# A change to a kernel

A Trainium2 kernel in raw Bass. Each change is traced through the code before it is run; then its result is given, and at the end why.

## The inputs

From the reference program:

~~~python
D_MODEL = 1024
BATCH = 1
SEQ = 512
DEPTH = 1
N_HEADS = 8
N_KV_HEADS = 2
HEAD_DIM = 64
GQA_GROUP = N_HEADS // N_KV_HEADS
ATTN_DIM = N_HEADS * HEAD_DIM
KV_DIM = N_KV_HEADS * HEAD_DIM
WINDOW = 128
ATTN_BLOCK = 128
ROT_DIM = HEAD_DIM // 4
ROPE_THETA = 500000.0
CONV_DIM = D_MODEL // 2
CONV_WIDTH = 3
SPLIT_SIZES = (ATTN_DIM, KV_DIM, KV_DIM, CONV_DIM, CONV_DIM, CONV_DIM, D_MODEL, D_MODEL)
PROJ_WIDTH = sum(SPLIT_SIZES)
SPLIT_POINTS = tuple(int(v) for v in np.cumsum(SPLIT_SIZES)[:-1])
N_GROUPS = 4
EXPERTS_PER_GROUP = 8
N_EXPERTS = N_GROUPS * EXPERTS_PER_GROUP
TOP_K = 2
D_FF_EXPERT = D_MODEL // 4
MOE_BLOCK = 128
NORM_EPS = 1e-6
MASK_VALUE = -1e30
DEPTH_2 = 2
ROPE_DIM = HEAD_DIM // 4
Q_BLOCK = 128
D_FF = 4 * D_MODEL
A_HEADS = 8
A_NOPE = HEAD_DIM - ROPE_DIM
A_KV_RANK = 256
IDX_HEADS = 8
IDX_DIM = 64
TOPK_MAX = 256
B_HEADS = 8
C_HEADS = 16
C_KV_GROUPS = 2
C_HPG = C_HEADS // C_KV_GROUPS
CMP_LEN = 32
CMP_STRIDE = 16
CMP_HIDDEN = 2 * HEAD_DIM
def setup_inputs(seed=0):
    out = dict(first_inputs(seed))
    for name, value in second_inputs(seed + 1).items():
        if name != "x":
            out[name + "_2"] = value
    return out
def setup_inputs(seed=0):
    import zlib
    import numpy as np
    out = dict(_drawn_inputs(seed))
    spreads = {}
    factors = {'q_norm_g': 6.533,
     'k_norm_g': 6.849,
     'attn_sink': 8.0,
     'b_router_group': 7.468,
     'b_router_expert': 4.617,
     'attn_norm_2': 3.842,
     'a_kv_norm_2': 8.0,
     'a_kidx_norm_2': 6.146,
     'c_b_gate_2': 18.426,
     'c_pe_k_2': 134.875,
     'c_pe_v_2': 188.552,
     'final_norm_2': 22.824,
     'mlp_norm_2': 4.717}
    for name, (base, spread) in spreads.items():
        noise = np.random.default_rng([zlib.crc32(name.encode()), seed]).standard_normal(out[name].shape)
        drawn = base * np.exp(spread * noise) if base else spread * noise
        out[name] = __import__('jax').numpy.asarray(drawn.astype(out[name].dtype))
    for name, factor in factors.items():
        out[name] = (out[name] * factor).astype(out[name].dtype)
    return out
~~~

## The kernel

This version passes the check below. Parts that the changes do not touch are left out, as marked.

~~~python
import concourse.bass as bass
from concourse import mybir
from concourse.alu_op_type import AluOpType as ALU
from contextlib import ExitStack
import numpy as np
F32 = mybir.dt.float32
F32R = mybir.dt.float32r
I32 = mybir.dt.int32
ACT = mybir.ActivationFunctionType
X = mybir.AxisListType.X
P = 128
T = 512
NT = T // P
D = 1024
KD = D // P
HD = 64
ROT = 8
EPS = 1e-6
NEG = -1e30
SCALE = HD ** -0.5
E = 32
G = 4
# ... lines 23 to 28 stand in the diff
F = 4096
NF = F // P
N_CMP = 31
CMP_LEN, CMP_STRIDE = 32, 16
CMP_TURN, CMP_FIRST, CMP_SECOND = 6, 16, 40
QUAD, WIDE = 4, 66
KEEP = 128
RING = 3
BIG = 18952
SLOT = 4096
# ... lines 39 to 84 left out
def mlp_steps():
    steps, job = [], 0
    order = [("up", 0)]
    for e in range(1, EIGHTHS):
        order += [("up", e), ("down", e - 1)]
    for kind, e in order + [("down", EIGHTHS - 1)]:
        steps.append((kind, e, job))
        job += UP_JOBS if kind == "up" else DOWN_JOBS
# ... lines 93 to 95 left out
JOBS, WIDTH = {}, {}
_at = 0
for _n, _w in (("vec", 1),
               ("norm0", KD), ("kv", NT), ("q", 2 * NT), ("cc", 4), ("cx", 4), ("cb", 4), ("ga", KD),
               ("gc0", 4), ("turn_q", 6), ("gc1", 4), ("turn_o0", 4), ("merge", 2 * KD), ("wo", 3 * NT), ("tail1", NT + KD),
               ("ranks", 1), ("table", 1), ("moe", 5 * PAIRS),
# ... lines 102 to 107 left out
    JOBS[_n], WIDTH[_n] = _at, _w
    _at += _w
TAIL = {"wo": 1, "ao": 3, "mlp0": 4, "no": 5}
SPLIT_NORMS = (3, 4, 5)
def job(stage, i):
    n = i - WIDTH[stage]
    return JOBS[stage] + i if n < 0 else JOBS[f"tail{TAIL[stage]}"] + (0, 1, 2, 5)[n]
# ... lines 115 to 120 left out
def split_pieces():
    pieces = []
    def stage(chunk, k, cuts, name, first, per):
        for n, (c0, c1) in enumerate(cuts):
            pieces.append((chunk, k, c0, c1, job(name, first + per * (n + 1) - 1), start))
# ... lines 126 to 132 left out
    for n in range(4):
        for c, chunk in enumerate(("cp", "ap")):
            pieces.append((chunk, 4, 2 * P * n, 2 * P * (n + 1), job("merge", 4 * n + 2 + c), start))
    start = len(pieces)
    for c in range(2):
        stage(f"wo{c}", KD, halves, "wo", 2 * NT * c, NT)
# ... lines 139 to 141 left out
    for l, name in enumerate(("ao", "no")):
# ... lines 143 to 145 left out
        for kind, e, first in MLP_STEPS:
            if kind == "up":
                stage(f"up{l}{e}", KD, halves, f"mlp{l}", first, 2)
            else:
                stage(f"down{l}{e}", UP_JOBS, ((0, 512), (512, 1024)), f"mlp{l}", first, NT)
# ... lines 151 to 176 left out
def moe_job(b, what):
    return MOE_JOBS[what, b]
def weight_plan(w):
# ... lines 180 to 184 left out
    def whole(name, src, last=None):
# ... lines 186 to 207 left out
    def mlp(l):
        down = kview(w["mlp_w2_2"][l])
# ... lines 210 to 225 left out
def build(nc, w, out):
    ctx = ExitStack()
    with ctx:
# ... lines 229 to 236 left out
        def sem(name):
            return ctx.enter_context(nc.semaphore(name))
# ... lines 239 to 241 left out
        hT = sb("hT", [P, KD, T])
        tok = sb("tok", [P, NT, D])
        ring = sb("ring", [P, RING, SLOT])
        big = sb("big", [P, BIG])
        scr = sb("scr", [P, 7, T])
# ... lines 247 to 254 left out
        psS = [ctx.enter_context(nc.psum_tensor(f"psS{i}", [P, 512], F32)) for i in range(2)]
# ... lines 256 to 264 left out
        earlier = cst("before")
# ... lines 266 to 285 left out
        merged_whole = tok.rearrange("p t d -> p (t d)").rearrange("p (m n) -> p m n", m=KD)
        moe_parts = (("logit", 144), ("w1", 512), ("w2", 512), ("w3", 512), ("oh1", 128), ("oh2", 128), ("asg", 128),
                    ("rank", 128), ("cnt", 32), ("spill", 32), ("incl", 32), ("obase", 32), ("s", 256), ("xg", 2048),
                    ("xT", 2048), ("sg", 512), ("hid", 512), ("hidT", 512), ("y", 2048), ("picked", NT * D), ("down", 4096))
        a2 = carve(moe_parts)
        a3_parts = (("bv", NT * 8 * WIDE), ("bqT", 2048), ("bkT", 2048), ("aqT", 2048), ("kiT", 512), ("krT", 512),
                    ("ckvT", 1024), ("wb", 64), ("sel", 1152), ("kh", 2048), ("vh", NT * 8 * WIDE),
                    ("ncum", 512), ("sp", 96))
        a3 = carve(a3_parts)
        a4 = carve((("keys", 4096), ("part", 1024), ("win", 3072), ("queries", 4096), ("kv", NT * 776), ("gate", 192),
                    ("kc", 64), ("vcBD", 256), ("hid", 512), ("cmpst", 64), ("cmpout", 512)))
        hT_hi = over("hT_hi", [P, KD, T], "hT", 0)
# ... lines 298 to 300 left out
        hid_hi = [over(f"hid_hi{i}", [P, UP_JOBS, T], *at) for i, at in enumerate((("tok", 0), ("big", 12288)))]
        hid_lo = [over(f"hid_lo{i}", [P, UP_JOBS, T], *at) for i, at in enumerate((("tok", 2048), ("big", 14336)))]
        a1_gc = sum(n for _, n in a1_parts[:-1])
        hT_hi_early = over("hT_hi_early", [P, KD, T], "big", a1_gc)
        hT_lo_early = over("hT_lo_early", [P, KD, T], "tok", 0)
        conv_hi, conv_lo = (over(name, [P, 4, T], "hT", at) for name, at in (("conv_hi", 0), ("conv_lo", 4 * T)))
        attn_hi = over("attn_hi", [P, 4, T], "big", 0)
        attn_lo = over("attn_lo", [P, 4, T], "scr", 0)
# ... lines 309 to 314 left out
        nsa_q = [over("nsa_q0", [P, 8, T], "hT", 0), over("nsa_q1", [P, 8, T], "big", 8192)]
# ... lines 316 to 321 left out
        ring_lo = [over(f"ring_lo{i}", [P, SLOT], "ring", SLOT * i) for i in range(RING)]
        q_w_hi = [over(f"q_w_hi{i}", [P, 2048], "big", a1_gc - 4096 + 2048 * i) for i in range(2)]
        early_hi = [over(f"early_hi{i}", [P, KD * P], *at) for i, at in enumerate((("scr", 5 * T), ("big", BIG - KD * P)))]
# ... lines 325 to 328 left out
        proj_ready = sem("proj_ready")
# ... lines 330 to 368 left out
        rows_stored = sem("rows_stored")
        gathered = [sem(f"gathered{i}") for i in range(2)]
        gu_ready = sem("gu_ready")
        gu_taken = sem("gu_taken")
# ... lines 373 to 375 left out
        spill_arrived = sem("spill_arrived")
# ... lines 377 to 381 left out
        spill_part = sem("spill_part")
        spill_hidden = sem("spill_hidden")
# ... lines 384 to 388 left out
        picked = [sem(f"picked{i}") for i in range(NT)]
# ... lines 390 to 398 left out
        stored = sem("stored")
        second_in_hi = sem("second_in_hi")
        second_in_lo = sem("second_in_lo")
        conv_in_hi = sem("conv_in_hi")
        conv_in_lo = sem("conv_in_lo")
        attn_in_hi = sem("attn_in_hi")
        attn_in_lo = sem("attn_in_lo")
# ... lines 406 to 413 stand in the diff
        cmp_zeroed = sem("cmp_zeroed")
        dve_chain = sem("dve_chain")
        act_chain = sem("act_chain")
        block = ctx.enter_context(nc.Block())
        items, groups, ending = [], [], {}
        def tok_part(t, h):
            return tok[:, t, h * HD:(h + QUAD) * HD].rearrange("p (j d) -> p j d", d=HD)
        def close_group(**what):
# ... lines 422 to 430 left out
            groups.append(dict(kind=kind, first=first, end=len(items), quad=quads + 1, part=parts + 1, add=adds + 1,
                               **what))
        band, causal = cst("band"), cst("causal")
        for g in range(2):
            for t in range(NT):
                lo, hi = max(0, t - 1), min(NT - 1, t + 1)
                n = (hi - lo + 1) * P
                for j in range(4):
                    items.append(dict(kind="band", head=4 * g + j, t=t, n=n, blocks=list(range(lo, hi + 1)),
                                      mask=band[:, (lo - t + 1) * P:(lo - t + 1) * P + n],
                                      scores=[(band_q[:, 4 * g + j, t * P:(t + 1) * P],
                                               band_k[:, g, part, lo * P:lo * P + n]) for part in range(2)],
# ... lines 443 to 460 left out
        for h in range(8):
# ... lines 462 to 468 left out
            close_group(to=tok[:, :, (8 + h) * HD:(9 + h) * HD], adds=False)
        for h in range(8):
# ... lines 471 to 477 left out
            close_group(to=tok[:, :, h * HD:(h + 1) * HD], adds=False)
# ... lines 479 to 485 left out
        part_out = a4["part"][:, 0:QUAD * HD].rearrange("p (j d) -> p j d", d=HD)
# ... lines 487 to 493 left out
        def pair_group(c, g, branch, t):
            n = (t + 1) * P
            for j in range(4 * c, 4 * c + 4):
                items.append(dict(kind="pair", head=8 * g + j, t=t, n=n, blocks=list(range(t + 1)), mask=cmask(t),
                                  scores=[(query(j, g)[:, t * P:(t + 1) * P], nsa_k[:, branch, g, part, 0:n])
                                          for part in range(2)],
# ... lines 500 to 505 left out
        def cmp_group(c, t):
# ... lines 507 to 509 left out
            heads = tok[:, t, :].rearrange("p (g j d) -> p g j d", g=2, d=HD)[:, :, 4 * c:4 * c + 4, :]
# ... lines 511 to 520 left out
        S, PR, PT = ([scr[:, i, :] for i in at] for at in ((0, 1), (2, 3, 4), (5, 6)))
# ... lines 522 to 531 left out
        xg = a2["xg"].rearrange("p (b n) -> p b n", b=2)
        xT = a2["xT"].rearrange("p (b k n) -> p b k n", b=2, k=KD)
        hot_row = a2["xg"][:, 0:2 * NT * P].rearrange("p (c n) -> p c n", c=2 * NT)
        hot_block = a2["xT"][:, 0:2 * NT * NB].rearrange("p (c n) -> p c n", c=2 * NT)
        sg = a2["sg"].rearrange("p (b n) -> p b n", b=2)
        ehid = a2["hid"].rearrange("p (b n) -> p b n", b=2)
        ehidT = a2["hidT"].rearrange("p (b n) -> p b n", b=2)
        ey = a2["y"].rearrange("p (b n) -> p b n", b=2)
        at_oh = sum(n for _, n in moe_parts[:[k for k, _ in moe_parts].index("oh1")])
        at = sum(n for _, n in moe_parts[:[k for k, _ in moe_parts].index("xg")])
        rows_of = [a2["picked"].rearrange("p (t n) -> p t n", t=NT),
                   big[:, at:at + NT * D].rearrange("p (t n) -> p t n", t=NT)]
        krd = scr[:, 2, :].rearrange("p (t n) -> p t n", t=NT)
        kid = scr[:, 3, :].rearrange("p (t n) -> p t n", t=NT)
        wuk = a3["aqT"][:, 0:1024].rearrange("p (m h d) -> p m h d", m=2, h=8)
        asg = a2["asg"].rearrange("p (t n) -> p t n", t=NT)
        gexp, pexp = a2["w1"][:, 32:48], a2["s"][:, 24:28]
        sp_terms = a3["sp"][:, 64:96].rearrange("p (t n) -> p t n", t=NT)
        def sp_part(k):
            return a3["sp"][:, 32 * k:32 * k + 32]
# ... lines 552 to 586 left out
        in_ring = [n for n in names if n != "experts"]
        slot_of = {n: i % RING for i, n in enumerate(in_ring)}
        gu_slot = [experts_at % RING, (experts_at + 1) % RING]
        dn_slot = (experts_at + 2) % RING
        arrived_at, total = {}, [0] * RING
        for name, pieces, _ in plan:
            if name != "experts":
                total[slot_of[name]] += 16 * len(pieces)
# ... lines 595 to 604 stand in the diff
                return proj_ready, JOBS[name] + int(n) + 1
            if last:
                return proj_ready, job(*last) + 1
            return weight_lo, max(n for n, piece in enumerate(SPLIT) if piece[0] == name) + 1
        def product(eng, n, i=0):
            eng.wait_ge(proj_ready, i * 10 + (n + 1))
        def copied(eng, n, i=0):
            eng.wait_ge(proj_evacuated[n % 2], i * 5 + (n // 2 + 1))
# ... lines 613 to 617 left out
        def raw_piece(c):
            name, k, c0, c1, _, _ = SPLIT[c]
            words = [pieces[0][1] for n, pieces, _ in plan if n == name][0]
            return slot(name)[:, 0:words].rearrange("p (k n) -> p k n", k=k)[:, :, c0:c1]
        def part(parts, c):
# ... lines 623 to 636 left out
        def piece_used(eng, c):
            if c >= SPLIT[c][5] + 2:
                product(eng, SPLIT[c - 2][4])
        def turned_whole(t, half):
            return scr[:, (2 * t + half) % 6, :].rearrange("p (k n) -> p k n", k=4)
        def shifted(n, dst, copy, eng):
            product(eng, n)
            copy(dst[0:HD, :], bank(n)[0:HD, :])
            copy(dst[HD:P, 0:T - 1], bank(n)[HD:P, 1:T]).then_inc(proj_evacuated[n % 2], 1)
        def spilled(eng):
            eng.wait_ge(slots_ready, 2)
            return eng.value_load(spill_expert[0:1, 0:1], min_val=0, max_val=SPILL)
        @block.sync
        def _(sp):
# ... lines 651 to 695 stand in the diff
                    experts()
                    sp.wait_ge(picked[NT - 1], 32)
                    continue
                s = slot_of[name]
                if s in held:
                    sp.wait_ge(*held[s])
                for piece in pieces:
                    first, words, width, c0, c1, src = piece
                    dst = ring[:, s, first:first + words].rearrange("p (k n) -> p k n", n=width)[:, :, c0:c1]
                    sp.dma_start(dst, src).then_inc(w_arrived[s], 16)
                held[s] = last_use(name, last)
            for t in range(NT):
                sp.wait_ge(final_ready, t + 1)
                sp.dma_start(out[0][t * P:(t + 1) * P, :], tok[:, t, :]).then_inc(stored, 16)
            sp.wait_ge(stored, NT * 16)
        @block.gpsimd
        def _(pool):
            def split_weight(c):
                piece_used(pool, c)
                pool.wait_ge(weight_hi, c + 1)
                nc.gpsimd.tensor_tensor(part(w_lo, c), raw_piece(c), part(w_hi, c).bitcast(F32), ALU.subtract)\
# ... lines 717 to 722 left out
            product(pool, JOBS["gc1"] + 3)
# ... lines 724 to 733 left out
            pool.wait_ge(rows_stored, 16)
            for b in range(PAIRS):
                if b >= 2:
                    product(pool, moe_job(b - 2, "turn") + 1)
                pool.indirect_dma_start(xg[:, b % 2, :], None, rows_dram[:, :],
                                        bass.IndirectOffsetOnAxis(ap=slot_token[:, b:b + 1], axis=0))\
                    .then_inc(gathered[b % 2], 16)
            def fetch(outputs):
                for p in range(2):
                    pool.wait_ge(y_written[p], 16 * (PAIRS // 2))
                for t in range(NT):
                    for k in range(2):
                        c = k * NT + t
                        pool.indirect_dma_start(rows_of[k][:, t, :], None, outputs,
                                                bass.IndirectOffsetOnAxis(ap=yrow[:, c:c + 1], axis=0))\
                            .then_inc(picked[t], 16)
            with pool.If(spilled(pool) > 0):
                for j in range(SPILL):
                    pool.wait_ge(spill_free, j + 1)
                    pool.indirect_dma_start(xg[:, 0, :], None, rows_dram[:, :],
                                            bass.IndirectOffsetOnAxis(ap=slot_token[:, PAIRS + j:PAIRS + j + 1], axis=0))\
# ... lines 755 to 757 left out
            with pool.Else():
                fetch(y_dram[0:PAIRS * P, :])
            pool.wait_ge(combined, NT)
            nc.gpsimd.memset(wuk.rearrange("p m h d -> p (m h d)"), 0.0).then_inc(latent_zeroed, 1)
            nc.gpsimd.memset(scr[:, 2, :], 0.0).then_inc(latent_zeroed, 1)
# ... lines 763 to 772 left out
            product(pool, JOBS["bv"] + 2 * NT - 1)
# ... lines 774 to 787 left out
            product(pool, job("nq", WIDTH["nq"] - 1))
# ... lines 789 to 794 left out
        def _(pe):
# ... lines 796 to 802 left out
            def turn(n, sources, i=0):
# ... lines 804 to 807 left out
                ins.then_inc(proj_ready, 1)
            def token_major(stage, name, width, first=0, before_norm=None):
                need(name)
                s = slot(name)
                for t in range(NT):
                    o = begin(job(stage, first + t))
                    for k in range(KD):
                        ins = pe.matmul(o[:, 0:width], hT[:, k, t * P:(t + 1) * P], s[:, k * width:(k + 1) * width],
                                        start=(k == 0), stop=(k == KD - 1))
                    ins.then_inc(proj_ready, 1)
                    if before_norm:
                        tail(before_norm, t)
            def feature_major(first, name, some=range(4)):
                need(name)
                s = slot(name)
                for m in some:
# ... lines 824 to 827 left out
                    ins.then_inc(proj_ready, 1)
# ... lines 829 to 905 left out
            def turn_twice(n, sources):
# ... lines 907 to 912 left out
                ins.then_inc(proj_ready, 1)
            def split_product(n, width, terms):
# ... lines 915 to 920 left out
                ins.then_inc(proj_ready, 1)
            def piece(c):
                pe.wait_ge(weight_lo, c + 1)
                pe.wait_ge(weight_hi, c + 1)
                return part(w_hi, c), part(w_lo, c)
            def split_token_major(stage, chunk, first, low, before_norm=None, high=hT_hi):
                for half in range(2):
                    c = SPLIT_AT[chunk] + half
                    wh, wl = piece(c)
                    for t in range(NT):
                        split_product(job(stage, first + NT * half + t), wh.shape[2],
# ... lines 932 to 940 left out
            def out_projection(n, name):
                for k in range(KD):
                    turn(JOBS[f"turn_o{n}"] + k, [tok[:, t, k * P:(k + 1) * P] for t in range(NT)])
# ... lines 944 to 948 left out
            def mlp(l):
                stage = f"mlp{l}"
                for kind, e, first in MLP_STEPS:
                    for half in range(2):
                        wh, wl = piece(SPLIT_AT[f"{kind}{l}{e}"] + half)
                        if kind == "up":
                            for f in range(2):
                                split_product(job(stage, first + 2 * half + f), T,
                                              [(wh[:, k, f * P:(f + 1) * P], wl[:, k, f * P:(f + 1) * P],
                                                hT_hi[:, k, :], hT_lo[:, k, :]) for k in range(KD)])
                        else:
                            pe.wait_ge(hidden_lo, l * NF + (e + 1) * UP_JOBS)
                            pe.wait_ge(hidden_hi, l * NF + (e + 1) * UP_JOBS)
                            for t in range(NT):
                                split_product(job(stage, first + NT * half + t), 512,
# ... lines 964 to 993 left out
            for c in range(4):
                turn(JOBS["turn_o0"] + c, [tok[:, t, c * P:(c + 1) * P] for t in range(NT)])
# ... lines 996 to 1001 left out
            for m in range(KD):
                for c, (high, low) in enumerate(((conv_hi, conv_lo), (attn_hi, attn_lo))):
                    wh, wl = piece(SPLIT_AT["cp"] + 2 * (m // 2) + c)
                    cols = slice(m % 2 * P, (m % 2 + 1) * P)
                    split_product(JOBS["merge"] + 2 * m + c, T, [(wh[:, k, cols], wl[:, k, cols], high[:, k, :], low[:, k, :])
# ... lines 1007 to 1009 left out
            split_token_major("wo", "wo0", 0, merged_lo, high=merged_hi)
            split_token_major("wo", "wo1", 2 * NT, merged_lo, TAIL["wo"], merged_hi)
# ... lines 1012 to 1022 left out
            ins.then_inc(proj_ready, 1)
# ... lines 1024 to 1028 left out
            ins.then_inc(proj_ready, 1)
            def turn_rows(b):
                p = b % 2
                pe.wait_ge(gathered[p], (b // 2 + 1) * 16)
                for c in range(2):
                    turn(moe_job(b, "turn") + c, [xg[:, p, (4 * c + k) * P:(4 * c + k + 1) * P] for k in range(4)])
            def hidden(b):
                pe.wait_ge(gu_taken, b + 1)
                turn(moe_job(b, "hidden"), [ehid[:, b % 2, k * P:(k + 1) * P] for k in range(2)])
# ... lines 1038 to 1057 stand in the diff
                    pe.wait_ge(gu_taken, b - 1)
                for k in range(KD):
                    if k == KD // 2 and b + 1 < PAIRS:
                        turn_rows(b + 1)
# ... lines 1062 to 1068 stand in the diff
            turn_rows(0)
            for b in range(PAIRS):
                expert_pair(b)
            hidden(PAIRS - 1)
            down(PAIRS - 1)
            def spill_block(j):
                pe.wait_ge(spill_gathered, j * 16)
                for c in range(2):
                    for k in range(4):
                        ins = pe.transpose(psT[c][:, k * P:(k + 1) * P], xg[:, 0, (4 * c + k) * P:(4 * c + k + 1) * P], ident)
                ins.then_inc(spill_turned, 1)
# ... lines 1080 to 1086 stand in the diff
                for k in range(2):
                    ins = pe.transpose(psS[1][:, k * P:(k + 1) * P], ehid[:, 0, k * P:(k + 1) * P], ident)
                ins.then_inc(spill_hidden_turned, 1)
                pe.wait_ge(spill_hidden_copied, j)
# ... lines 1091 to 1097 stand in the diff
            with pe.If(spilled(pe) > 0):
                product(pe, moe_job(PAIRS - 1, "down") + 1)
                pe.nop().then_inc(spill_free, 1)
                with pe.Fori(1, SPILL + 1) as j:
                    spill_block(j)
            norm(2)
            normed_in(2)
            token_major("ax", "ax", 352)
# ... lines 1106 to 1116 left out
            for j in range(4):
# ... lines 1118 to 1121 left out
                ins.then_inc(proj_ready, 1)
            for t in range(NT):
# ... lines 1124 to 1126 left out
                ins.then_inc(proj_ready, 1)
            for j in range(4):
                turn(JOBS["turn_qi"] + j, [tok[:, t, 512 + j * P:512 + (j + 1) * P] for t in range(NT)])
# ... lines 1130 to 1133 left out
            ins.then_inc(proj_ready, 1)
            copied_all(pe, "turn_qi", 4)
            for t in range(1, NT):
                for h in range(8):
                    n, r = JOBS["index"] + 8 * (t - 1) + h, 64 * (h % 2)
                    pe.matmul(begin(n)[:, 0:(t + 1) * P], qiT[r:r + 64, h // 2, t * P:(t + 1) * P],
                              kiT[r:r + 64, 0:(t + 1) * P], start=True, stop=True).then_inc(proj_ready, 1)
            feature_major(JOBS["bq"], "bq")
            for j in range(4):
                turn(JOBS["turn_aq"] + j, [tok[:, t, j * P:(j + 1) * P] for t in range(NT)])
# ... lines 1144 to 1162 left out
            def queries(j):
                turn(JOBS["turn_nq"] + j, [tok[:, t, j * P:(j + 1) * P] for t in range(NT)])
# ... lines 1165 to 1169 left out
            def compress(step):
# ... lines 1171 to 1178 left out
                elif step == CMP_FIRST:
                    copied_all(pe, "cmp", 5)
                    for s, kind in enumerate("kv"):
# ... lines 1182 to 1188 left out
                        ins.then_inc(proj_ready, 1)
                elif step == CMP_SECOND:
# ... lines 1191 to 1197 left out
                    ins.then_inc(proj_ready, 1)
# ... lines 1199 to 1203 left out
                    ins.then_inc(proj_ready, 1)
# ... lines 1205 to 1213 left out
        def _(act):
# ... lines 1215 to 1224 left out
            def norm_tile(n, t):
# ... lines 1226 to 1234 left out
                A(tok[:, t, :], x[:, t, :], ACT.Square, accum_out=ss[:, c]).then_inc(sumsq_ready, 1)
# ... lines 1236 to 1249 left out
            def norm(n):
# ... lines 1251 to 1257 left out
                if n == 1:
                    act.wait_ge(normed, NT * 2)
                    act.dma_start(rows_dram.rearrange("(t p) d -> p t d", p=P), tok[:, :, :]).then_inc(rows_stored, 16)
# ... lines 1261 to 1286 left out
            def split_weight(c):
# ... lines 1288 to 1290 left out
                A(part(w_hi, c), raw_piece(c), ACT.Copy).then_inc(weight_hi, 1)
# ... lines 1292 to 1323 left out
            for dst, src in loads:
                act.dma_start(dst, src).then_inc(const_loaded, 16)
# ... lines 1326 to 1329 left out
            for dst, src in later_loads:
                act.dma_start(dst, src).then_inc(params_loaded, 16)
# ... lines 1332 to 1335 left out
            for k in range(KD):
                A(hT_hi_early[:, k, :], hT[:, k, :], ACT.Copy).then_inc(early_in_hi, 1)
# ... lines 1338 to 1405 left out
            def hidden_out(b):
# ... lines 1407 to 1410 left out
                A(ehidT[:, b % 2, :], bank(n)[:, 0:F_E], ACT.Copy).then_inc(proj_evacuated[n % 2], 1)
# ... lines 1412 to 1424 left out
            def expert_pair(b):
# ... lines 1426 to 1430 left out
                act.wait_ge(gu_ready, b + 1)
                if b >= 2:
                    act.wait_ge(gu_taken, b - 1)
                A(sg[:, p, :], psS[p][:, 0:F_E], ACT.Sigmoid).then_inc(silu_ready, 1)
                if b:
                    outputs(b - 1)
            def spill_block(j):
                act.wait_ge(spill_gu, j)
                A(sg[:, 0, :], psS[0][:, 0:F_E], ACT.Sigmoid).then_inc(spill_silu, 1)
                act.wait_ge(spill_hidden_turned, j)
                A(ehidT[:, 0, :], psS[1][:, 0:F_E], ACT.Copy).then_inc(spill_hidden_copied, 1)
# ... lines 1442 to 1445 left out
                act.dma_start(y_dram[bass.ds(j * P + (PAIRS - 1) * P, P), :], ey[:, 0, :]).then_inc(spill_written, 16)
# ... lines 1447 to 1453 left out
            with act.If(spilled(act) > 0):
                act.wait_ge(y_written[0], 16 * (PAIRS // 2))
# ... lines 1456 to 1460 left out
            for k in range(KD):
                A(second_hi[:, k, :], hT[:, k, :], ACT.Copy).then_inc(second_in_hi, 1)
# ... lines 1463 to 1588 left out
        def _(dve):
# ... lines 1590 to 1594 left out
            def tt(o, a, b, op):
                return nc.vector.tensor_tensor(o, a, b, op)
# ... lines 1597 to 1647 left out
            def rope(view, heads, temps, signal=None):
# ... lines 1649 to 1661 left out
                else:
                    tt(x2, t3, t4, ALU.add).then_inc(signal, 1)
# ... lines 1664 to 1719 left out
            def weigh(g):
                group, f = groups[g], quad_factor(g)
                if group["kind"] in ("band", "pair"):
                    dve.wait_ge(factor_part, group["part"])
# ... lines 1724 to 1797 left out
            for k in range(KD):
                dve.wait_ge(early_in_hi, k + 1)
                tt(hT_lo_early[:, k, :], hT[:, k, :], hT_hi_early[:, k, :].bitcast(F32), ALU.subtract).then_inc(early_in_lo, 1)
# ... lines 1801 to 1863 left out
            for m in range(KD):
# ... lines 1865 to 1868 left out
                for c in range(2):
                    copied(dve, JOBS["merge"] + 2 * m + c)
# ... lines 1871 to 1874 left out
            for c in range(3):
                for t in range(NT):
                    add_to_x("wo", NT * c + t, t, 256 * c, 256 * (c + 1))
            norm(1, lambda t: add_to_x("wo", 3 * NT + t, t, 768, 1024))
            logit = a2["logit"].rearrange("p (t n) -> p t n", t=NT)
            dve.wait_ge(logits_ready, NT)
            link(tt(logit, psS[0][:, 0:NT * 36].rearrange("p (t n) -> p t n", t=NT),
# ... lines 1882 to 1892 left out
            def s4(k):
                return a2["s"][:, 4 * k:4 * k + 4]
            where, gbest, best1, best2, den, pick = (s4(k) for k in range(6))
            g16 = a2["w1"][:, 0:16].rearrange("p (t n) -> p t n", t=NT)
            hot_g = a2["w1"][:, 16:32].rearrange("p (t n) -> p t n", t=NT)
            work = a2["w2"][:, 0:128].rearrange("p (t n) -> p t n", t=NT)
            inside = a2["w3"][:, 0:128].rearrange("p (t n) -> p t n", t=NT)
            oh = [a2[k].rearrange("p (t n) -> p t n", t=NT) for k in ("oh1", "oh2")]
# ... lines 1901 to 1917 left out
            steps = a2["s"][:, 160:160 + KD - 1]
            link(ts(steps, iota[:, 0:KD - 1], 65.0, float(ROWS), ALU.add, ALU.mult))
            link(nc.vector.memset(a2["w2"][:, 160:192], 1.0))
            n = JOBS["ranks"]
            o = evac_to(n)
            rank = a2["rank"].rearrange("p (t n) -> p t n", t=NT)
            cnt, spill, incl, obase = a2["cnt"], a2["spill"], a2["incl"], a2["obase"]
            nc.vector.tensor_copy(a2["rank"], o[:, 0:P])
            nc.vector.tensor_copy(cnt, o[:, P:P + E]).then_inc(proj_evacuated[n % 2], 1)
            copied(dve, n)
            def over(dst, src, count, op):
                each_step = a2["w3"][:, 256:256 + count * (KD - 1)].rearrange("p (c n) -> p c n", c=count)
                link(tt(each_step, src.unsqueeze(2).broadcast_to([P, count, KD - 1]),
# ... lines 1931 to 1933 left out
            link(nc.vector.tensor_tensor_scan(incl, a2["w2"][:, 160:192], spill, 0.0, ALU.mult, ALU.add))
            link(tt(obase, incl, spill, ALU.subtract))
            link(ts(obase, obase, float(PAIRS - 1), None, ALU.add))
            rk, ek, ob, q, tmp, blk, row, upper = (a2["s"][:, 32 + 8 * j:40 + 8 * j] for j in range(8))
            shape = [P, 2, NT, E]
            both = big[:, at_oh:at_oh + 2 * NT * E].rearrange("p (k t n) -> p k t n", k=2, t=NT)
            work4 = a2["w3"][:, 0:256].rearrange("p (k t n) -> p k t n", k=2, t=NT)
            work8 = a2["w3"][:, 0:256].rearrange("p (c n) -> p c n", n=E)
# ... lines 1942 to 1950 left out
            link(ts(upper, ek, float(PAIRS), None, ALU.is_ge))
            link(nc.vector.scalar_tensor_tensor(out=ek, in0=upper, scalar=-float(PAIRS), in1=ek, op0=ALU.mult, op1=ALU.add))
# ... lines 1953 to 1973 left out
            which, number = a2["s"][:, 176:176 + SPILL], a2["s"][:, 192:192 + SPILL]
            reach = a2["w3"][:, 0:SPILL * E].rearrange("p (j n) -> p j n", j=SPILL)
# ... lines 1976 to 1982 left out
            gain2 = row_gain
            def turned_rows(b):
                n = moe_job(b, "turn")
                if b >= 2:
                    dve.wait_ge(gu_ready, b - 1)
                for half in range(2):
                    product(dve, n + half)
# ... lines 1990 to 2004 stand in the diff
            def spill_block(j):
                dve.wait_ge(spill_turned, j)
                for half in range(2):
                    ins = tt(xT[:, 0, 4 * half:4 * half + 4, :], psT[half][:, :].rearrange("p (k n) -> p k n", k=4),
# ... lines 2009 to 2017 stand in the diff
            def combine(t):
                dve.wait_ge(picked[t], 32)
                for k in range(2):
                    ins = nc.vector.scalar_tensor_tensor(out=x[:, t, :], in0=rows_of[k][:, t, :], scalar=g12[:, k, t:t + 1],
                                                         in1=x[:, t, :], op0=ALU.mult, op1=ALU.add)
                    if k == 0:
                        link(ins)
                ins.then_inc(combined, 1)
            norm(2, combine)
            for k in range(KD):
                dve.wait_ge(second_in_hi, k + 1)
                tt(second_lo[:, k, :], hT[:, k, :], second_hi[:, k, :].bitcast(F32), ALU.subtract).then_inc(second_in_lo, 1)
            copied_all(dve, "ax", NT)
            sq = scr[:, 4:6, :].rearrange("p a n -> p (a n)")
            temps = scr.rearrange("p a n -> p (a n)")[:, 0:1024]
# ... lines 2033 to 2053 left out
            for half in range(2):
                for t in range(NT):
                    n = JOBS["aq"] + NT * half + t
                    ts(tok[:, t, 256 * half:256 * (half + 1)], evac_to(n)[:, 0:256], SCALE).then_inc(proj_evacuated[n % 2], 1)
            copied_all(dve, "ai", 2 * NT)
            rope(tok[:, :, 512:1024].rearrange("p t (h d) -> p t h d", d=HD), 8, temps)
            copied_all(dve, "aq", 2 * NT)
            rope(tok[:, :, 0:512].rearrange("p t (h d) -> p t h d", d=HD), 8, temps)
# ... lines 2062 to 2093 left out
            temps = scr.rearrange("p a n -> p (a n)")
# ... lines 2095 to 2098 left out
            for c in range(4):
                for t in range(NT):
                    n = JOBS["nq"] + NT * c + t
                    ts(tok[:, t, :].rearrange("p (j g d) -> p j g d", g=2, d=HD)[:, 4 * (c % 2):4 * (c % 2) + 4, c // 2, :],
                       evac_to(n)[:, 0:256].rearrange("p (j d) -> p j d", d=HD), SCALE).then_inc(proj_evacuated[n % 2], 1)
                if c % 2 == 1:
                    copied_all(dve, "nq", NT * (c + 1))
                    dve.wait_ge(heads_ready, 3 + c // 2)
                    rope(tok.rearrange("p t (j g d) -> p t j g d", g=2, d=HD)[:, :, :, c // 2, :], 8, temps, heads_ready)
# ... lines 2108 to 2183 left out
~~~

## The check

Each version is built for the chip and then run in the instruction-level simulator with its race detector on. The run must end, and the outputs must be finite and agree with the reference within bounds. A version can fail by a data race, a semaphore race, a deadlock, NaN or inf, wrong values, a read of memory that it has not written, or a refusal by the build. The simulator fills memory that was never written with NaN and refuses most reads of bytes that still belong to an earlier tile.

## Change 1, to the kernel above

~~~diff
--- before.py
+++ after.py
@@ -23,6 +23,7 @@
 EG = E // G
 F_E = 256
 PAIRS = E // 2
+UNITS = 5
 ROWS = P // 2
 SPILL = 15
 NB = PAIRS + SPILL
@@ -406,8 +407,8 @@
         merged = sem("merged")
         merged_in_hi = sem("merged_in_hi")
         merged_in_lo = sem("merged_in_lo")
-        gu_arrived = [sem(f"gu_arrived{i}") for i in range(2)]
-        dn_arrived = [sem(f"dn_arrived{i}") for i in range(2)]
+        gu_arrived = [sem(f"gu_arrived{i}") for i in range(UNITS)]
+        dn_arrived = [sem(f"dn_arrived{i}") for i in range(UNITS)]
         hidden_part = sem("hidden_part")
         latent_zeroed = sem("latent_zeroed")
         latent_weights = sem("latent_weights")
@@ -595,10 +596,12 @@
                 arrived_at[name] = total[slot_of[name]]
         def slot(name):
             return ring[:, slot_of[name], :]
-        gu_words = [[ring[:, i, :] for i in gu_slot], [hT.rearrange("p k n -> p (k n)"), a2["picked"]]]
-        dn_words = [[words[:, p * 2048:(p + 1) * 2048] for p in range(2)] for words in (ring[:, dn_slot, :], a2["down"])]
-        gu = [[words.rearrange("p (h k n) -> p k h n", h=2, k=KD) for words in half] for half in gu_words]
-        dn = [[words.rearrange("p (k n) -> p k n", k=2) for words in half] for half in dn_words]
+        gu_words = [ring[:, gu_slot[0], :], ring[:, gu_slot[1], :], a2["picked"], hT.rearrange("p k n -> p (k n)"),
+                    tok.rearrange("p t d -> p (t d)")]
+        dn_words = [scr[:, 0:4, :].rearrange("p a n -> p (a n)"), ring[:, dn_slot, 0:2048], ring[:, dn_slot, 2048:4096],
+                    a2["down"][:, 0:2048], a2["down"][:, 2048:4096]]
+        gu = [words.rearrange("p (h k n) -> p k h n", h=2, k=KD) for words in gu_words]
+        dn = [words.rearrange("p (k n) -> p k n", k=2) for words in dn_words]
         def last_use(name, last):
             if isinstance(last, str):
                 name, n = last.split("+")
@@ -651,45 +654,58 @@
             for t in range(NT):
                 sp.dma_start(x[:, t, :], w["x"][0][t * P:(t + 1) * P, :]).then_inc(x_loaded[t], 16)
             held = {}
-            def load_gate_up(buffer, e, signal):
+            def load_gate_up(unit, e, signal):
                 for o, a in ((0, w["w_gate_e"]), (KD * F_E, w["w_up_e"])):
                     src = a[0][e].rearrange("e (p k) n -> p (e k n)", k=KD)
-                    sp.dma_start(buffer[:, o:o + KD * F_E], src).then_inc(signal, 16)
-            def load_down(buffer, e, signal):
-                src = w["w_down_e"][0][e].rearrange("e (k p) n -> p (e k) n", p=P)
-                sp.dma_start(buffer, src).then_inc(signal, 16)
-            def one(e):
-                return slice(e, e + 1)
+                    sp.dma_start(gu_words[unit][:, o:o + KD * F_E], src).then_inc(signal, 16)
+            def load_down(unit, e, signal):
+                src = w["w_down_e"][0][e].rearrange("e (p k) n -> p (e k n)", k=2)
+                sp.dma_start(dn_words[unit], src).then_inc(signal, 16)
             def experts():
-                for half in range(2):
-                    sp.wait_ge(*held[gu_slot[half]])
-                    load_gate_up(gu_words[0][half], one(PAIRS * half), gu_arrived[0])
+                def gate_up(n):
+                    if n >= UNITS:
+                        sp.wait_ge(gu_ready, (n - UNITS) // 2 + 1)
+                    e = PAIRS * (n % 2) + n // 2
+                    load_gate_up(n % UNITS, slice(e, e + 1), gu_arrived[n % UNITS])
+                def down(n):
+                    if n >= UNITS:
+                        product(sp, moe_job((n - UNITS) // 2, "down") + 1)
+                    e = PAIRS * (n % 2) + n // 2
+                    load_down(n % UNITS, slice(e, e + 1), dn_arrived[n % UNITS])
+                sp.wait_ge(*held[gu_slot[0]])
+                gate_up(0)
+                product(sp, JOBS["merge"] + 2 * KD - 1)
+                down(0)
+                sp.wait_ge(*held[gu_slot[1]])
+                gate_up(1)
+                product(sp, job("wo", WIDTH["wo"] - 1))
                 sp.wait_ge(*held[dn_slot])
-                for half in range(2):
-                    load_down(dn[0][half], one(PAIRS * half), dn_arrived[0])
-                product(sp, job("wo", WIDTH["wo"] - 1))
-                load_gate_up(gu_words[1][1], one(PAIRS + 1), gu_arrived[1])
-                for half in range(2):
-                    load_down(dn[1][half], one(PAIRS * half + 1), dn_arrived[1])
+                down(1)
+                gate_up(2)
+                down(2)
+                down(3)
                 sp.wait_ge(logits_ready, NT)
-                load_gate_up(gu_words[1][0], one(1), gu_arrived[1])
-                for b in range(2, PAIRS):
-                    sp.wait_ge(gu_ready, b - 1)
-                    for half in range(2):
-                        load_gate_up(gu_words[b % 2][half], one(PAIRS * half + b), gu_arrived[b % 2])
-                    product(sp, moe_job(b - 2, "down") + 1)
-                    for half in range(2):
-                        load_down(dn[b % 2][half], one(PAIRS * half + b), dn_arrived[b % 2])
+                gate_up(3)
+                down(4)
+                sp.wait_ge(rows_stored, 16)
+                gate_up(4)
+                gate_up(5)
+                down(5)
+                for b in range(3, PAIRS):
+                    gate_up(2 * b)
+                    gate_up(2 * b + 1)
+                    down(2 * b)
+                    down(2 * b + 1)
                 with sp.If(spilled(sp) > 0):
                     for j in range(SPILL):
                         sp.wait_ge(spill_free, j + 1)
                         e = sp.value_load(spill_expert[0:1, j + 1:j + 2], min_val=0, max_val=E - 1)
-                        load_gate_up(gu_words[0][0], bass.ds(e, 1), spill_arrived)
-                        load_down(dn[0][0], bass.ds(e, 1), spill_arrived)
+                        load_gate_up(0, bass.ds(e, 1), spill_arrived)
+                        load_down(0, bass.ds(e, 1), spill_arrived)
                     sp.wait_ge(spill_free, SPILL + 1)
                 for half in range(2):
-                    held[gu_slot[half]] = (gu_ready, PAIRS - 1)
-                held[dn_slot] = (proj_ready, moe_job(PAIRS - 2, "down") + 2)
+                    held[gu_slot[half]] = (gu_ready, PAIRS)
+                held[dn_slot] = (proj_ready, moe_job(PAIRS - 1, "down") + 2)
             sp.wait_ge(const_loaded, CONST_LOADS * 16)
             for name, pieces, last in plan:
                 if name == "experts":
@@ -1038,20 +1054,22 @@
             def down(b):
                 p, n = b % 2, moe_job(b, "down")
                 copied(pe, moe_job(b, "hidden"))
-                pe.wait_ge(dn_arrived[p], 32 * (b // 2 + 1))
+                for n in (2 * b, 2 * b + 1):
+                    pe.wait_ge(dn_arrived[n % UNITS], 16 * (n // UNITS + 1))
                 for part in range(2):
                     o = begin(n + part)
                     for k in range(2):
                         for half in range(2):
                             at = ROWS * half
                             ins = pe.matmul(o[at:at + ROWS, :], ehidT[:, p, k * P + at:k * P + at + ROWS],
-                                            dn[p][half][:, k, part * 512:(part + 1) * 512], start=(k == 0), stop=(k == 1))
+                                            dn[(2 * b + half) % UNITS][:, k, part * 512:(part + 1) * 512], start=(k == 0), stop=(k == 1))
                     ins.then_inc(proj_ready, 1)
             def expert_pair(b):
                 p = b % 2
                 if b:
                     hidden(b - 1)
-                pe.wait_ge(gu_arrived[p], 64 * (b // 2 + 1))
+                for n in (2 * b, 2 * b + 1):
+                    pe.wait_ge(gu_arrived[n % UNITS], 32 * (n // UNITS + 1))
                 for m in range(2):
                     copied(pe, moe_job(b, "turn") + m)
                 if b >= 2:
@@ -1062,7 +1080,7 @@
                     for half in range(2):
                         at = ROWS * half
                         ins = pe.matmul(psS[p][at:at + ROWS, :].rearrange("p (h n) -> p h n", h=2), xT[:, p, k, at:at + ROWS],
-                                        gu[p][half][:, k], start=(k == 0), stop=(k == KD - 1))
+                                        gu[(2 * b + half) % UNITS][:, k], start=(k == 0), stop=(k == KD - 1))
                 ins.then_inc(gu_ready, 1)
                 if b:
                     down(b - 1)
@@ -1080,7 +1098,7 @@
                 pe.wait_ge(spill_arrived, j * 48)
                 pe.wait_ge(spill_scaled, j)
                 for k in range(KD):
-                    ins = pe.matmul(psS[0][:, :].rearrange("p (h n) -> p h n", h=2), xT[:, 0, k, :], gu[0][0][:, k],
+                    ins = pe.matmul(psS[0][:, :].rearrange("p (h n) -> p h n", h=2), xT[:, 0, k, :], gu[0][:, k],
                                     start=(k == 0), stop=(k == KD - 1))
                 ins.then_inc(spill_gu, 1)
                 pe.wait_ge(spill_hidden, j)
@@ -1091,7 +1109,7 @@
                 for half in range(2):
                     for k in range(2):
                         ins = pe.matmul(psO[half][:, :], ehidT[:, 0, k * P:(k + 1) * P],
-                                        dn[0][0][:, k, half * 512:(half + 1) * 512], start=(k == 0), stop=(k == 1))
+                                        dn[0][:, k, half * 512:(half + 1) * 512], start=(k == 0), stop=(k == 1))
                 ins.then_inc(spill_down, 1)
                 pe.wait_ge(spill_copied, j)
                 pe.nop().then_inc(spill_free, 1)
@@ -1990,15 +2008,17 @@
                     tt(xT[:, b % 2, 4 * half:4 * half + 4, :], bank(n + half)[:, :].rearrange("p (k n) -> p k n", k=4),
                        gain2[:, 4 * half:4 * half + 4].unsqueeze(2).broadcast_to([P, 4, P]), ALU.mult)\
                         .then_inc(proj_evacuated[(n + half) % 2], 1)
+            def by_row(a, split=False):
+                return a.rearrange("p (k m) -> p k m", k=2) if split else a.rearrange("p (m k) -> p k m", k=2)
             def expert_pair(b):
                 p = b % 2
                 if b + 1 < PAIRS:
                     turned_rows(b + 1)
                 o = psS[p]
                 dve.wait_ge(silu_ready, b + 1)
-                tt(ehid[:, p, :], o[:, 0:F_E], sg[:, p, :], ALU.mult).then_inc(hidden_part, 1)
+                tt(sg[:, p, :], o[:, 0:F_E], sg[:, p, :], ALU.mult).then_inc(hidden_part, 1)
                 dve.wait_ge(hidden_part, b + 1)
-                tt(ehid[:, p, :], o[:, F_E:2 * F_E], ehid[:, p, :], ALU.mult).then_inc(gu_taken, 1)
+                tt(by_row(ehid[:, p, :], True), by_row(o[:, F_E:2 * F_E]), by_row(sg[:, p, :]), ALU.mult).then_inc(gu_taken, 1)
             turned_rows(0)
             for b in range(PAIRS):
                 expert_pair(b)
@@ -2009,9 +2029,10 @@
                              gain2[:, 4 * half:4 * half + 4].unsqueeze(2).broadcast_to([P, 4, P]), ALU.mult)
                 ins.then_inc(spill_scaled, 1)
                 dve.wait_ge(spill_silu, j)
-                tt(ehid[:, 0, :], psS[0][:, 0:F_E], sg[:, 0, :], ALU.mult).then_inc(spill_part, 1)
+                tt(sg[:, 0, :], psS[0][:, 0:F_E], sg[:, 0, :], ALU.mult).then_inc(spill_part, 1)
                 dve.wait_ge(spill_part, j)
-                tt(ehid[:, 0, :], psS[0][:, F_E:2 * F_E], ehid[:, 0, :], ALU.mult).then_inc(spill_hidden, 1)
+                tt(by_row(ehid[:, 0, :], True), by_row(psS[0][:, F_E:2 * F_E]), by_row(sg[:, 0, :]), ALU.mult)\
+                    .then_inc(spill_hidden, 1)
             with dve.If(spilled(dve) > 0):
                 with dve.Fori(1, SPILL + 1) as j:
                     spill_block(j)
~~~

### Trace

1. The hunks in order.
- Constants: `UNITS = 5`.
- Semaphores: `gu_arrived` and `dn_arrived` go from 2 to 5 each.
- Buffers: `gu_words`/`dn_words` become flat lists of five units in `ring`, `a2["picked"]`, `hT`, `tok`, `scr` and `a2["down"]`.
- SP loads: one unit at a time, new waits, a new down layout `(p k)`, new `held` values.
- PE `down` and `expert_pair`: waits per unit in a loop over `n`, operands by unit.
- PE spill: `gu[0]`, `dn[0]`.
- DVE: `by_row`, the first product now into `sg`, the second permuted into `ehid`; the same in the spill block.

2. Unit sizes. A gate/up unit holds two halves of KD * F_E = 2048 words, 4096 in all. `ring[:, i, :]` is 4096, `picked` is NT * D = 4096, `hT` 8 * 512 = 4096, `tok` 4 * 1024 = 4096. A down unit needs 2 * 1024 = 2048: `scr[:, 0:4, :]` is 4 * 512, the halves of the ring slot and of `a2["down"]` are 2048 each. All fit.

3. Do the SP waits form a cycle? `gate_up(5)` waits `gu_ready` >= 1, met by pair 0, which uses units 0 and 1. `down(5)` waits for `moe_job(0, "down") + 1`, which runs at the end of `expert_pair(1)` and needs gate units 2 and 3 and down units 0 and 1, all loaded already. In the middle, b = 8: `gate_up(16)` waits (16-5)//2+1 = 6 and `gate_up(17)` waits 7, both below the pair being loaded. Last, `gate_up(31)` waits 14. `down(31)` waits for down of pair 13, which comes in `expert_pair(14)`, needing gate units n = 28 and 29, issued earlier. No cycle.

4. Arrival counts. Gate unit n gets two DMAs of 16 on semaphore n % 5, and PE waits `32 * (n // UNITS + 1)`. For n = 5 the count is 64 on unit 0. Down has one DMA, 16 * (n // 5 + 1). Load n+5 is issued only after pair n//2 has used the unit, so PE had already waited for load n; two loads on one semaphore are not in flight together. The Trainium skill's warning about two DMAs sharing a semaphore is therefore met.

5. Does the new row order agree? `"e (p k) n -> p (e k n)"` puts down row 2p+k on partition p, index k. `by_row(ehid, True)[p, k, m]` is column k*128+m, and it receives source column 2m+k. `hidden` transposes `ehid[:, b % 2, k * P:(k + 1) * P]`, so partition m holds feature 2m+k. The contraction agrees, in the spill block too.

6. `sg` now holds the partial product. ACT rewrites `sg[:, p, :]` after `act.wait_ge(gu_taken, b - 1)`, and `gu_taken` is now raised by the instruction that reads it last for pair b-2. DVE reads its own `sg` after `dve.wait_ge(hidden_part, b + 1)`. `ehid[:, p]` of pair b is written after `silu_ready` b+1, which follows `gu_ready` b+1, which on PE follows `hidden(b - 1)` and so the transposes of pair b-2. Closed.

7. PE `down`. The function starts with `p, n = b % 2, moe_job(b, "down")`. The new loop is `for n in (2 * b, 2 * b + 1):`. It rebinds `n` in the same function, and the line after is still `o = begin(n + part)`. Is `n` restored anywhere between? No printed line does so; the loop body is the `wait_ge` alone. So `begin` is called with 2b+1 and 2b+2 instead of the down jobs.

8. The numbers. Widths before "moe": 1+8+4+8+4+4+4+8+4+6+4+4+16+12+12+1+1 = 101, so `JOBS["moe"]` is 101. PE's order is turns of pair 0 (101, 102), turns of pair 1 (103, 104), hidden 0 (105), turns of pair 2 (106, 107), down 0 (108, 109). That matches 5 jobs a pair. `begin(108)`, `begin(109)` should be called; instead `begin(1)`, `begin(2)` are. `begin` itself is left out, but other code uses the job number as bank selector and evacuation count: `proj_evacuated[n % 2], i * 5 + (n // 2 + 1)` and `bank(n)`.

9. What is lost at down 0? Job 107 is the second turn of pair 2, in the odd bank. DVE reads it in `turned_rows(2)` through `bank(n + half)` and signals `proj_evacuated[1]`. `begin(109)` is where the reuse of that bank would be ordered. `begin(1)` also selects the odd job parity, but its evacuation requirement belongs to the start of the kernel and has long been met.
Does another wait cover 107? `copied(pe, moe_job(0, "hidden"))` is job 105, asking `proj_evacuated[1]` >= 53; job 107 would need 54. The `dn_arrived` waits concern SP's DMAs. So the matmul of part 0 may write the bank that DVE is still reading for job 107.

10. Second consequence. Part 0 goes to the odd bank and part 1 to the even one, whereas the output reader, by job numbers 108 and 109, expects even then odd. After part 0 raises `proj_ready` to 109, the reader of job 108 is released to read the even bank, while PE goes on to write part 1 there with no wait in between. Even without overlap, the halves would be exchanged. For b = 1 the true job is 113 (101+7+5), odd, so the bank parity agrees there, but the evacuation wait is still absent. Last pair, b = 15: `begin(31)`, `begin(32)`, again stale.

11. Does it hang instead? `proj_ready` is still incremented once per part, so counts agree, and early waits are looser rather than stricter. No hang follows. In `expert_pair` the same loop over `n` is harmless: its printed later lines use `p`, `b` and `moe_job(b, ...)` directly.

12. Remaining places. `gate_up(4)` writes `tok` after `rows_stored` 16, raised by the DMA that reads `tok`. `hT` is loaded after `logits_ready`, as unit 3. `scr[:, 0:4]` follows the last merge product, whose operand `attn_lo` sits there; other readers of `scr` in that stretch lie in left-out lines. Spill loads into unit 0 give 32 + 16 = 48, as `j * 48` asks.

13. Weighing. The rebound `n` strikes at the first down block on every schedule: the PSUM write by PE has nothing ordering it after DVE's read of job 107, and part 1 overlaps the release of the reader of job 108. The Trainium skill says in its PSUM page that TensorE writing a bank × quadrant another engine accesses at the same time is a collision. Wrong values through the exchanged halves would come later, if the race went unreported. The forecast is a data race on the projection banks.

Verdict before the run: it fails with a data race (chance of passing: 3 in 100).

### Result

The version failed with a data race.

~~~text
PsumBankConflict: PSUM bank conflict (core 0): DVE READ(psA1) and the earlier PE WRITE(psA1) both use PSUM bank 1, partitions 0-31, and nothing orders them: the earlier instruction is PE instruction #1916 and engine DVE is only synchronized with PE instructions through #1907.
Prior Instruction I-3568 :  PE Matmult wait:S[dn_arrived1]>=16 out=[dt.float32@psA1_set:[[512, 64], [1, 512]]] in=[dt.float32@scr_54_set:[[3584, 128], [1, 512]], dt.float32@big_53_set+7696:[[18952, 128], [1, 64]]] start_tensor_calc=True stop_tensor_calc=False tile_size=(128, 64) tile_position=(0, 0) 
Current Instruction I-16677 : DVE TensorTensor wait:S[proj_ready]>=108 out=[dt.float32@big_53_set+5136:[[18952, 128], [1, 512]]] in=[dt.float32@psA1_set:[[512, 128], [1, 512]], dt.float32@small_61_set+404:[[512, 128], [1, 4], [0, 128]]] op=AluOpType.mult  update:S[proj_evacuated1]++1
~~~

## Trying a fix

Steps 7 to 9 found this: PE #1916, waiting on `dn_arrived1`, is the first `down` product writing `psA1`, while DVE, at `proj_ready` >= 108, reads job 107 there. The repair must leave `n` as the down job; renaming the wait loop's variable does so.

~~~diff
--- before.py
+++ after.py
@@ -1055,6 +1055,6 @@
                 p, n = b % 2, moe_job(b, "down")
                 copied(pe, moe_job(b, "hidden"))
-                for n in (2 * b, 2 * b + 1):
-                    pe.wait_ge(dn_arrived[n % UNITS], 16 * (n // UNITS + 1))
+                for load in (2 * b, 2 * b + 1):
+                    pe.wait_ge(dn_arrived[load % UNITS], 16 * (load // UNITS + 1))
                 for part in range(2):
                     o = begin(n + part)
~~~

`begin(n + part)` again gets jobs 108 and 109 for pair 0, so each product takes the bank its reader expects and waits for its evacuation. The arrival counts do not change. The loop in `expert_pair` never uses `n` afterwards. The risk left is a fault hidden behind this one: a late reader of `scr` in left-out lines, or the end of the unit rotation in the spill path. The counts there close, so a pass is likely. Chance of passing: 88 in 100.

The patched version passed the check.

The run confirms that the renamed loop variable removes the reported race and that no second fault hid behind it in the check; the patched version was not run on a chip. The patch cures the fault, adds no wait and gives up nothing of the change. That `begin` carries the wait for the bank's evacuation is a guess at left-out lines.

## Why change 1 failed

A Python loop variable is a name of the enclosing function, and it keeps its last value after the loop. A job number that is taken before the loop and read after it must not share that name. The old single line `pe.wait_ge(dn_arrived[p], 32 * (b // 2 + 1))` bound nothing, so `n` stayed the down job.

A chip would be harmed: the Trainium skill's PSUM page says that TensorE writing and VectorE reading one bank and quadrant at once raises `PSUM_COLLISION` and that the read returns wrong data. Even without a simultaneous access, a down product that lands first overwrites the earlier job before DVE has read it.

The trace in hindsight. The forecast of the trace was right. Step 7 decided it by following the name `n` past the loop, and steps 8 and 9 reach the reported pair of accesses.

The body of `begin` and the `MOE_JOBS` table are left out; steps 8 and 9 rest on the printed order of PE's calls and on the visible uses of job numbers. The "again stale" of step 10 likewise rests on `begin`, and the output reader that step 10 speaks of stands in left-out lines too.

The exchanged halves of step 10 were not run to a result, since the race stopped the failing version first. In the patched version `n` is the down job again, and the outputs agree with the reference. The doubt in step 12 about other readers of `scr` did not turn into a fault in that run.

To carry over. When a change adds a Python loop inside a builder function, check whether its loop variable reuses a name set earlier and read afterwards; here the reused name picked both the PSUM bank and, likely, the evacuation wait.
